# A change to a kernel

A Trainium2 kernel in raw Bass. Each change is traced through the code before it is run; then its result is given, and at the end why.

## The inputs

From the reference program:

~~~python
D_MODEL = 1024
BATCH = 1
SEQ = 1024
DEPTH = 2
N_MEM = 256
EPS = 1e-6
CHUNK = 64
CONV_W = 4
GLA_HEADS = 4
GLA_DK = 64
GLA_DV = 128
GLA_KEY = GLA_HEADS * GLA_DK
GLA_VAL = GLA_HEADS * GLA_DV
GLA_GATE_RANK = 16
GLA_GATE_NORM = 16.0
LRU_WIDTH = D_MODEL // 2
LRU_BLOCKS = 4
LRU_BLOCK = LRU_WIDTH // LRU_BLOCKS
LRU_C = 8.0
AB_IN = 2 * GLA_KEY + 2 * GLA_VAL + GLA_GATE_RANK + 2 * LRU_WIDTH
AB_MIX = GLA_VAL + LRU_WIDTH
GDN_HEADS = 8
GDN_DK = 128
GDN_DV = 128
GDN_KEY = GDN_HEADS * GDN_DK
GDN_VAL = GDN_HEADS * GDN_DV
GDN_CONV_CH = 2 * GDN_KEY + GDN_VAL
GDN_IN = GDN_CONV_CH + GDN_VAL + 2 * GDN_HEADS
XA_HEADS = 4
XA_DH = D_MODEL // XA_HEADS
D_FF = 4 * D_MODEL
N_EVEN = (DEPTH + 1) // 2
N_ODD = DEPTH // 2
kernel_name = "hybrid_gla_rglru_gdn_memxattn_block"
F32 = jnp.float32
~~~

The reference program's inputs, by name, type and shape:

~~~text
x: float32 [1, 1024, 1024]
mem: float32 [1, 256, 1024]
mix_pre_g: float32 [2, 1024]
mix_post_g: float32 [2, 1024]
ab_w_in: float32 [1, 1024, 2576]
gla_gk_w2: float32 [1, 16, 256]
gla_gk_b: float32 [1, 256]
gla_norm_g: float32 [1, 128]
lru_conv_w: float32 [1, 4, 512]
lru_conv_b: float32 [1, 512]
lru_w_a: float32 [1, 4, 128, 128]
lru_b_a: float32 [1, 512]
lru_w_x: float32 [1, 4, 128, 128]
lru_b_x: float32 [1, 512]
lru_lambda: float32 [1, 512]
ab_w_out: float32 [1, 1024, 1024]
gdn_w_in: float32 [1, 1024, 4112]
gdn_conv_w: float32 [1, 4, 3072]
gdn_a_log: float32 [1, 8]
gdn_dt_bias: float32 [1, 8]
gdn_norm_g: float32 [1, 128]
gdn_w_out: float32 [1, 1024, 1024]
xa_pre_g: float32 [2, 1024]
xa_mem_g: float32 [2, 1024]
xa_post_g: float32 [2, 1024]
xa_w_q: float32 [2, 1024, 1024]
xa_w_kv: float32 [2, 1024, 2048]
xa_w_o: float32 [2, 1024, 1024]
mlp_pre_g: float32 [2, 1024]
mlp_post_g: float32 [2, 1024]
mlp_w1: float32 [2, 1024, 4096]
mlp_w2: float32 [2, 4096, 1024]
~~~

## The kernel

This version passes the check below. Parts that the changes do not touch are left out, as marked.

~~~python
from contextlib import ExitStack
import concourse.bass as bass
from concourse import mybir
F32 = mybir.dt.float32
F32R = mybir.dt.float32r
U8 = mybir.dt.uint8
ALU = mybir.AluOpType
ACT = mybir.ActivationFunctionType
AX_X = mybir.AxisListType.X
ds = bass.ds
P = 128
D = 1024
# ... lines 13 to 17 left out
NCH = SEQ // CH
LEVELS = 7
# ... lines 20 to 66 left out
        self.slot, self.prev, self.nth, self.after, self.lag = [], [], [], [], []
# ... lines 68 to 143 left out
def build(nc, xT, memT, wstream, lru_w, gk_w2, pvec_in, consts_in, masks_in, outT):
# ... lines 145 to 147 left out
    with ExitStack() as ctx:
# ... lines 149 to 162 left out
        masks = place("masks", 124416, [P, 2 * LEVELS + 2, P], U8)
# ... lines 164 to 170 left out
        ps = ctx.enter_context(nc.psum_tensor("ps", [P, 8, HALF], F32))
# ... lines 172 to 174 left out
        DIAG, COMPACT, CAUSAL = LEVELS, LEVELS + 1, 2 * LEVELS + 1
# ... lines 176 to 187 left out
        def bank(b, n=1):
# ... lines 189 to 224 left out
        xa_s, xa_t, xa_v, xa_max, xa_exp, xa_norm, xa_pt, xa_o = (
            sem(f"xa_{k}") for k in ("scores", "transposed", "weighted", "max", "exp", "norm", "pt", "out"))
# ... lines 227 to 253 left out
        inv = range(LEVELS - 1)
# ... lines 255 to 264 left out
        pdve = [Steps(sem(f"gdn_prep_dve{g}"), "m sc mn vb z at " + " ".join(f"z{n}" for n in inv)) for g in range(2)]
# ... lines 266 to 298 left out
        def halves(ap, level):
            half = CH >> (level + 1)
# ... lines 301 to 363 left out
        def _(pool):
            def gla_decays(c):
# ... lines 366 to 368 left out
                for level in range(LEVELS):
                    b_lo, b_up = halves(b, level)
                    e_lo, e_up = halves(e[:, level], level)
# ... lines 372 to 374 left out
                    if level == 3:
# ... lines 376 to 381 left out
            def gla_operands(c):
# ... lines 383 to 386 left out
                for level in range(LEVELS):
                    if level == 4:
                        pool.wait_ge(gexp.sem, gexp.at("b", c))
                    e_lo, e_up = halves(e[:, level], level)
                    tt(e_lo, e_lo, halves(k, level)[0], ALU.mult)
                    last = tt(e_up, e_up, halves(q, level)[1], ALU.mult)
                    if level == 3:
# ... lines 394 to 432 left out
        def _(eng):
# ... lines 434 to 661 left out
            def mixer0():
# ... lines 663 to 720 left out
                    eng.wait_ge(gstate.sem, gstate.at("S", c - 1))
# ... lines 722 to 731 left out
                def output_rms(c):
                    eng.wait_ge(o_stat, c + 1)
                    link(A(sq[:], bank(6), ACT.Ln, scale=1.0 / P, bias=eps_col))
                    A(bank(6), sq[:], ACT.Exp, scale=-0.5).then_inc(o_rstd, 1)
# ... lines 736 to 746 left out
                for c in range(NCH):
# ... lines 748 to 763 left out
                    if c:
                        output_rms(c - 1)
# ... lines 766 to 772 left out
                output_rms(NCH - 1)
# ... lines 774 to 779 left out
            def mixer1():
# ... lines 781 to 816 left out
                beta = small[:, 64:128].rearrange("p (c h) -> p c h", c=NCH)
                ba = unit(9)[:, 0:128].rearrange("p (c k) -> p c k", c=NCH)
                A(beta, ba[:, :, 0:GDN_H], ACT.Sigmoid).then_inc(ba_sig, 1)
                eng.wait_ge(ba_x, 1)
                A(unit(9)[:, 192:256], unit(9)[:, 128:192], ACT.Abs).then_inc(ba_sig, 1)
                eng.wait_ge(ba_sig, 2)
                A(unit(9)[:, 192:256], unit(9)[:, 192:256], ACT.Exp, scale=-1.0)
                A(unit(9)[:, 256:264], pvec[:, COL["gdn_a_log"]:COL["gdn_a_log"] + 8], ACT.Exp).then_inc(ba_exp, 1)
                body(1)
                link.loop(GDN_H - 3, 0, lambda i: body(2, i))
                count["split"] += 4 * (GDN_H - 4)
                body(7)
                def in_dram(kind):
                    done = 16 + 32 * GDN_H
                    eng.wait_ge(stored[kind in (1, 2)], done - 16 if kind in (0, 1) else done)
                def load(kind, g, c):
                    eng.dma_start(hd(kind, g), qkvz[kind, 4 * g:4 * g + 4, :, ds(c * CH, CH)].rearrange("h p n -> p h n")) \
                        .then_inc(loaded[g][kind], 16)
                def loads(g, p):
                    eng.wait_ge(pdve[g].sem, pdve[g].at("at", p - 1))
                    eng.wait_ge(ppool[g].sem, ppool[g].at("qg", p - 1))
                    eng.wait_ge(fpe[g].sem, fpe[g].at("ks", p - 1))
                    for kind in (1, 0, 2):
                        load(kind, g, p)
                def key_squares(g, p):
                    eng.wait_ge(pdve[g].sem, pdve[g].at("sc", p - 1))
                    eng.wait_ge(ppe[g].sem, ppe[g].at("kt", p))
                    for k in range(4):
                        A(hd(14, g)[:, k, :], gb(g, 1)[:, k * P:(k + 1) * P], ACT.Square,
                          accum_out=gs[g]["rk"][:, k:k + 1])
                    eng.wait_ge(ppool[g].sem, ppool[g].at("kd", p - 1))
                    pact[g].done(A(un(7, g), gb(g, 1), ACT.Copy), "kc", p)
                def query_squares(g, p):
                    eng.wait_ge(fdve[g].sem, fdve[g].at("sv", p - 1))
                    eng.wait_ge(ppe[g].sem, ppe[g].at("qt", p))
                    for k in range(4):
                        last = A(hd(8, g)[:, k, :], gb(g, 2)[:, k * P:(k + 1) * P], ACT.Square,
                                 accum_out=gs[g]["sq"][:, k:k + 1])
                    pact[g].done(last, "sq")
                def norms(g, p):
                    link(A(gs[g]["rk"], gs[g]["rk"], ACT.Ln, bias=eps_col))
                    pact[g].done(A(gs[g]["rk"], gs[g]["rk"], ACT.Exp, scale=-0.5), "rk")
                def state_decay(g, p):
                    eng.wait_ge(fdve[g].sem, fdve[g].at("sv", p - 1))
                    eng.wait_ge(ppool[g].sem, ppool[g].at("qg", p - 1))
                    eng.wait_ge(pdve[g].sem, pdve[g].at("m", p))
                    pact[g].done(A(un(4, g), gb(g, 0), ACT.Exp), "eg")
                def decay(g, p):
                    pact[g].done(A(un(6, g), un(6, g), ACT.Exp), "E")
                def token_decay(g, p):
                    pact[g].done(A(gs[g]["egt"], gs[g]["g"], ACT.Exp), "gt")
                def new_values(g, c):
                    eng.wait_ge(fpe[g].sem, fpe[g].at("vn", c))
                    fact[g].done(A(un(16, g), gb(g, 3), ACT.Copy), "vn")
                def output_squares(g, c):
                    eng.wait_ge(fpe[g].sem, fpe[g].at("o", c))
                    for k in range(4):
                        last = A(hd(14, g)[:, k, :], gb(g, 3)[:, k * P:(k + 1) * P], ACT.Square,
                                 accum_out=gs[g]["oss"][:, k:k + 1])
                    fact[g].done(last, "osq")
                def output_rms(g, c):
                    eng.wait_ge(fdve[g].sem, fdve[g].at("ss", c))
                    link(A(gs[g]["ro"], gs[g]["oss"], ACT.Ln))
                    oact[g].done(A(gs[g]["ro"], gs[g]["ro"], ACT.Exp, scale=-0.5), "ro")
                def result_hi(g, c):
                    eng.wait_ge(odve[g].sem, odve[g].at("res", c))
                    met()
                    oact[g].done(A(act[:, 4 * g:4 * g + 4, 0, ds(c * CH, CH)], hd(19, g), ACT.Copy), "hi")
                def level(g, p, n):
                    eng.wait_ge(ppe[g].sem, ppe[g].at(f"q{n}", p))
                    if n == LEVELS - 2:
                        copy = A(Qt[g], gb(g, 0)[:, 0:P].rearrange("p (m n) -> p m n", m=2), ACT.Copy)
                    else:
                        copy = A(Qc[g], ps[:, 4 * g:4 * g + 2, 0:64].rearrange("p t (m n) -> p t m n", m=2), ACT.Copy)
                    pact[g].done(copy, f"q{n}")
                    eng.wait_ge(ppe[g].sem, ppe[g].at(f"t{n}", p))
                    pact[g].done(A(Xc[:, 2 * g:2 * g + 2, :], gb(g, 2)[:, 0:2 * P].rearrange("p (m n) -> p m n", m=2),
                                   ACT.Copy), f"t{n}")
                def diagonal(g, p):
                    for r, at in T64:
# ... lines 897 to 906 stand in the diff
                        level(*inverse, 1)
                    if prep:
                        state_decay(*prep)
                    if fin:
                        new_values(*fin)
                    if prep:
                        decay(*prep)
                    if inverse:
                        level(*inverse, 2)
                    if prep:
                        norms(*prep)
                        token_decay(*prep)
                        query_squares(*prep)
                    if inverse and not (isinstance(inverse[1], int) and inverse[1] == NCH - 1):
                        loads(inverse[0], inverse[1] + 1)
                    if inverse:
                        level(*inverse, 3)
                        level(*inverse, 4)
                    if old:
                        result_hi(*old)
                    if fin:
                        output_squares(*fin)
# ... lines 929 to 936 stand in the diff
                nc.scalar.preload_act_table_set("natural_log_exp_and_others")
                for kind in (1, 0, 2):
                    in_dram(kind)
                    for g in range(2):
                        load(kind, g, 0)
# ... lines 942 to 947 stand in the diff
                output_rms(1, NCH - 1)
                result_hi(1, NCH - 1)
                split_hi(plan.at["out1"][0] + 3)
            for s in (gexp, gqd, gev, gout, *pact, *fact, *oact):
                s.credit(eng)
            for t in range(KT):
                eng.dma_start(hres[:, t, :], xT[:, t, :]).then_inc(x_tile_in[t], 16)
            eng.dma_start(unit(10), lru_w).then_inc(lruw_in, 16)
            eng.dma_start(small[0:16, 0:256], gk_w2).then_inc(lruw_in, 16)
            eng.dma_start(unit(14, 2), masks_in.rearrange("p m n -> p (m n)")).then_inc(mask_in, 16)
            eng.wait_ge(const_in, 32)
            eng.wait_ge(cols_set, 2)
            for n in range(3):
                split_hi(n)
            first_parts()
            nc.scalar.preload_act_table_set("natural_log_exp_and_others")
            link(A(small[:, 284:288], pvec[:, COL["lru_lambda"]:COL["lru_lambda"] + 4], ACT.Abs))
            A(small[:, 284:288], small[:, 284:288], ACT.Exp, scale=-1.0).then_inc(lam_exp, 1)
            first_rstd()
            mixer0()
            for layer in range(2):
                if layer:
                    mixer1()
                mixer_out(layer)
                attention(layer)
                mlp(layer)
        @block.vector
        def _(eng):
            V = nc.vector
            TT, TS, STT = V.tensor_tensor, V.tensor_scalar, V.scalar_tensor_tensor
            link = Chain(eng, dve_chain)
            count = {"sq": 0, "adds": 0, "normed": 0, "split": 0}
            def met():
                eng.sem_inc(dve_waits, 1)
            def split_lo(n, before=0):
                assert n == count["split"], n
                count["split"] += 1
                s = plan.slot[n]
                eng.wait_ge(w_hi, before + (n + 1))
                TT(wlo[s][:], wraw[s][:], whi[s][:].bitcast(F32), ALU.subtract).then_inc(w_split, 1)
            def splits(u, before=0):
                for n in plan.splits(u):
                    if n >= count["split"]:
                        split_lo(n, before)
            def add_square(e, first, src=None):
                count["sq"] += 1
                if first:
                    return
                eng.wait_ge(sq_done, count["sq"])
                eng.wait_ge(sq_used, count["adds"])
                count["adds"] += 1
                TT(uh(SSQ, e), uh(SSQ, e), sq[:] if src is None else src, ALU.add).then_inc(sq_used, 1)
            def pre_square(t, e):
                add_square(e, t == 0, uh(t % 2, e))
            def normalised(k):
                eng.wait_ge(rstd_ready, k)
            def chain(b, e, post, k0, pre, pre_k0, before):
                normalised(norm_no(b, POST_B if e else POST_A))
                stage = ("xq0", "mlp0", "mix1", "xq1", "mlp1", None)[b]
                def normed(t):
                    count["normed"] += 1
                    STT(out=uh(t, e), in0=uh(t, e), scalar=col(post, k0 + t), in1=uh(RSTD, e), op0=ALU.mult,
                        op1=ALU.mult).then_inc(normed_done, 1)
                def lo(t):
                    eng.wait_ge(hi_ready, READY[stage] + 8 * e + t + 1)
                    STT(out=ph(t, 1, e), in0=hh(t, e), scalar=col(pre, pre_k0 + t), in1=ph(t, 0, e).bitcast(F32),
                        op0=ALU.mult, op1=ALU.subtract).then_inc(act_ready, 1)
                normed(0)
                first = count["normed"]
                for t in range(KT):
                    before(t)
                    if t < KT - 1:
                        normed(t + 1)
                    eng.wait_ge(normed_done, first + t)
                    TT(hh(t, e), hh(t, e), uh(t, e), ALU.add).then_inc(h_new, 1)
                    if stage and t:
                        lo(t - 1)
                if stage:
                    lo(KT - 1)
            def pre_sums(b, e):
# ... lines 1028 to 1309 left out
            def mixer0():
# ... lines 1311 to 1372 left out
                def first_decays(c):
                    e, b = gla["E"][c % 2], work[:, 16:18, c * CH:(c + 1) * CH]
                    for level in range(LEVELS):
                        b_lo, b_up = halves(b, level)
                        e_lo, e_up = halves(e[:, level], level)
# ... lines 1378 to 1380 left out
                        if level == 3:
# ... lines 1382 to 1459 left out
            def mixer1():
# ... lines 1461 to 1535 left out
                def differences(g, p):
# ... lines 1537 to 1539 left out
                    pdve[g].done(STT(out=un(6, g), in0=un(6, g), scalar=-1.0, in1=un(6, g), op0=ALU.mult, op1=ALU.min), "m")
# ... lines 1541 to 1543 left out
                def factors(g, p):
# ... lines 1545 to 1547 left out
                    pdve[g].done(TT(gs[g]["nbeg"], gs[g]["nb"], gs[g]["egt"], ALU.mult), "sc")
                def values_(g, p):
                    on_pe(ppe[g], "vt", p)
                    pdve[g].done(TT(hd(9, g), heads_of(gb(g, 2)), over(gs[g]["brk"], P), ALU.mult), "vb")
                def matrix(g, p):
# ... lines 1553 to 1556 left out
                    pdve[g].done(last, "mn")
                def seed(g, p):
                    on_pe(ppe[g], "z", p)
                    met()
                    at = (LEVELS - 2) % 2 * 64
                    pairs = masks[:, COMPACT + (LEVELS - 2) // 2, at:at + 64]
                    pdve[g].done(V.copy_predicated(Zc[:, 4 * g:4 * g + 4, :], every(pairs, 4),
                                                   gb(g, 1)[:, 0:256].rearrange("p (h n) -> p h n", h=4)), "z")
                def scores(g, p):
                    on_pool(ppool[g], "LT", p)
                    on_pe(ppe[g], "qk", p)
                    pdve[g].done(TT(un(11, g), gb(g, 2), un(5, g), ALU.mult), "at")
                def level(g, p, n):
                    lv = LEVELS - 2 - n
                    w = 32 if lv else 64
                    on_pe(ppe[g], f"x{n}", p)
                    met()
                    for o in range(2):
                        hs = slice(4 * g + o, 4 * g + 4, 2)
                        data = gb(g, o)[:, 0:2 * w]
                        if lv:
                            new = upper(Zc[:, hs, :], lv)
                            at = (lv - 1) % 2 * 64
                            mask = upper(masks[:, COMPACT + (lv - 1) // 2, at:at + 64].unsqueeze(1), lv) \
                                .to_broadcast(list(new.shape))
                            copy = V.copy_predicated(new, mask, data.rearrange("p (m n t) -> p m n t", m=2,
                                                                               t=new.shape[3]))
                        else:
                            copy = V.tensor_copy(heads(13)[0:64, hs, 64:P], data[0:64].rearrange("p (m n) -> p m n", m=2))
                    pdve[g].done(copy, f"z{n}")
                def rhs(g, c):
                    on_pe(fpe[g], "ks", c)
                    for k in range(4):
                        last = STT(out=hd(9, g)[:, k, :], in0=gb(g, 3)[:, k * P:(k + 1) * P],
                                   scalar=gs[g]["nbeg"][:, k:k + 1], in1=hd(9, g)[:, k, :], op0=ALU.mult, op1=ALU.add)
                    fdve[g].done(last, "r")
                def next_scalars(g, c):
                    fdve[g].done(scalars(g, c if isinstance(c, int) and c == NCH - 1 else c + 1), "st")
                def kept_scalars(g, c):
                    TS(gs[g]["eq"], gs[g]["sq"], EPS * P, EPS * EPS * P, ALU.mult, ALU.add)
                    fdve[g].done(V.tensor_copy(gs[g]["egs"], last_column(4, g)), "sv")
                def state(g, c):
                    on_pe(fpe[g], "o", c)
                    for k in range(4):
                        s = hd(15, g)[:, k, :]
                        last = STT(out=s, in0=s, scalar=gs[g]["egs"][:, k:k + 1], in1=gb(g, 0)[:, k * P:(k + 1) * P],
                                   op0=ALU.mult, op1=ALU.add)
                    fdve[g].done(last, "s")
                def output_squares(g, c):
                    on_act(fact[g], "osq", c)
                    fdve[g].done(STT(out=gs[g]["oss"], in0=gs[g]["oss"], scalar=1.0 / P, in1=gs[g]["eq"], op0=ALU.mult,
                                     op1=ALU.add), "ss")
                def output_scaled(g, c):
                    on_act(oact[g], "ro", c)
                    odve[g].done(TT(hd(19, g), heads_of(gb(g, 3)), over(gs[g]["ro"], P), ALU.mult), "o2")
                def result(g, c):
                    on_pe(ope[g], "ot", c)
                    eng.wait_ge(loaded[g][3], 16 * c + 16)
                    odve[g].done(STT(out=un(19, g), in0=gb(g, 3), scalar=col("gdn_norm_g"), in1=un(3, g), op0=ALU.mult,
                                     op1=ALU.mult), "res")
                def result_lo(g, c):
                    on_act(oact[g], "hi", c)
                    odve[g].done(TT(act[:, 4 * g:4 * g + 4, 1, ds(c * CH, CH)], hd(19, g),
                                    act[:, 4 * g:4 * g + 4, 0, ds(c * CH, CH)].bitcast(F32), ALU.subtract), "lo")
                def slot(inverse, old, fin, prep):
                    if inverse:
                        level(*inverse, 0)
                    if prep:
                        differences(*prep)
                    if old:
                        output_scaled(*old)
                    if inverse:
                        level(*inverse, 1)
                    if prep:
                        identity(*prep)
                    if inverse:
                        rhs(*inverse)
                        level(*inverse, 2)
                    if prep:
                        factors(*prep)
                        matrix(*prep)
                    if inverse:
                        level(*inverse, 3)
                    if old:
                        result(*old)
                    if prep:
                        values_(*prep)
                    if inverse:
# ... lines 1645 to 1662 stand in the diff
                        result_lo(*old)
                for g in range(2):
                    scalars(g, 0).then_inc(gdn_first, 1)
                gdn_slots(link, slot, 8)
                output_scaled(0, NCH - 1)
                result(0, NCH - 1)
                state(1, NCH - 1)
                output_squares(1, NCH - 1)
                result_lo(0, NCH - 1)
                output_scaled(1, NCH - 1)
                result(1, NCH - 1)
                result_lo(1, NCH - 1)
                split_lo(plan.at["out1"][0] + 3)
            for s in (gsel, gstate, *pdve, *fdve, *odve):
                s.credit(eng)
            eng.wait_ge(const_in, 32)
            for n in range(3):
                split_lo(n)
            first_lo()
            eng.wait_ge(mask_in, 16)
            link(V.tensor_copy(masks[:], unit(14, 2).rearrange("p (m n) -> p m n", n=P)))
            decay_rates()
            mixer0()
            for layer in range(2):
                if layer:
                    mixer1()
                mixer_out(layer)
                attention(layer)
                mlp(layer)
        @block.tensor
        def _(eng):
            mm, tr = nc.tensor.matmul, nc.tensor.transpose
            link = Chain(eng, None)
            def met():
                eng.sem_inc(pe_waits, 1)
            def of_act(kt, hl, e):
                return act[:, kt, hl, E[e]]
            def of_hid(kt, hl, e):
                return hid[:, kt, hl, E[e]]
            def of_mem(kt, hl, e):
                return memhl[:, hl, kt * N_MEM:(kt + 1) * N_MEM]
            def units(pairs, e, rhs=of_act, kts=KT, first=0, width=HALF, ready=None, after=None, i=0, di=0):
                for kt in range(kts):
                    if ready:
                        eng.wait_ge(*ready(kt))
                    for n, u in pairs:
                        if kt == 0:
                            eng.wait_ge(w_split, 2 * MLP_T * i + (n + 1))
                            if plan.need[u] >= 0:
                                eng.wait_ge(evac, di * i + (plan.need[u] + 1))
                        s, at = plan.slot[n], first + kt * P
                        for hl, xp in ((0, 0), (0, 1), (1, 0)):
                            last = mm(out_of(u)[:, 0:width], (wlo if hl else whi)[s][:, at:at + P], rhs(kt, xp, e),
                                      start=kt == hl == xp == 0, stop=kt == kts - 1 and hl == 1)
                        if kt == kts - 1:
                            last.then_inc(unit_done, 1)
                    if after and kt in after:
                        after[kt]()
            def both_halves(n, u, i=0):
                eng.wait_ge(w_split, 4 * i + (n + 1))
                if plan.need[u] >= 0:
                    eng.wait_ge(evac, 4 * i + (plan.need[u] + 1))
                s = plan.slot[n]
                for kt in range(KT):
                    for hl, xp in ((0, 0), (0, 1), (1, 0)):
                        for e in range(2):
                            last = mm(out_of(u)[:, E[e]], (wlo if hl else whi)[s][:, kt * P:(kt + 1) * P],
                                      act[:, kt, xp, E[e]], start=kt == hl == xp == 0, stop=kt == KT - 1 and hl == 1)
                last.then_inc(unit_done, 1)
            def first_pair(n, u):
                eng.wait_ge(w_split, n + 2)
                for kt in range(KT):
                    eng.wait_ge(act_ready, kt + 1)
                    for j in range(2):
                        for hl, xp in ((0, 0), (0, 1), (1, 0)):
                            for e in range(2):
                                last = mm(out_of(u + j)[:, E[e]],
                                          (wlo if hl else whi)[plan.slot[n + j]][:, kt * P:(kt + 1) * P],
                                          act[:, kt, xp, E[e]], start=kt == hl == xp == 0,
                                          stop=kt == KT - 1 and hl == 1)
# ... lines 1743 to 1806 left out
            def attention(layer):
# ... lines 1808 to 1813 left out
                def scores(i):
                    h, e = HEADS[i]
                    eng.wait_ge(evac, u + 2 * i + 2)
                    if i == 0:
                        eng.wait_ge(v_ready, 4 * (layer + 1))
                    else:
                        eng.wait_ge(xa_exp, k8 + i)
                    if i == 1:
                        eng.wait_ge(rstd_ready, norm_no(b, PRE_B))
                    for j in range(4):
                        for d in range(XA_T):
                            last = mm(bank(4, 2)[:, j * N_MEM:(j + 1) * N_MEM], uh(10 + i % 2, d)[:, j * P:(j + 1) * P],
                                      kk[:, XA_T * h + d, :], start=d == 0, stop=d == 1)
                    last.then_inc(xa_s, 1)
# ... lines 1828 to 1849 left out
                def two(i):
                    weighted(i)
                    scores(i + 1)
                first_half(f"xq{layer}", b, [{3: lambda: scores(0)}, {3: pre_b, KT - 1: lambda: two(0)}])
# ... lines 1854 to 1905 left out
            def mixer0():
# ... lines 1907 to 1934 left out
                def pair(c, p):
# ... lines 1936 to 1942 left out
                    for lv in range(2):
                        level = 2 * p + lv
                        for h in range(GLA_H):
                            par, hp = h % 2, h // 2
                            rows = slice(64 * par, 64 * par + 64)
                            lhs = e[rows, level, hp, :] if level < DIAG else work[rows, 14 + hp, at]
                            rhs = e[rows, level, hp, :] if level < DIAG else work[rows, 12 + hp, at]
# ... lines 1950 to 1954 left out
                    eng.wait_ge(gstate.sem, gstate.at("S", c - 1))
# ... lines 1956 to 1960 left out
                    eng.wait_ge(gstate.sem, gstate.at("S", c - 1))
# ... lines 1962 to 1964 left out
                    for h in range(GLA_H):
                        par, hp = h % 2, h // 2
                        o = bank(6)[:, h * CH:(h + 1) * CH]
                        mm(o, gla["S"][:, h, :], gla["QE"][c % 2][:, hp, :], start=True, stop=False)
                        last = mm(o, gla["vtok"][:, h, :], gla["AT"][c % 2][:, 2 * par + hp, :], start=False, stop=True)
                    gfin.done(last, "o")
                    if c == NCH - 1:
                        return
                    for h in range(GLA_H):
                        par, hp = h % 2, h // 2
                        last = mm(ps[64 * par:64 * par + 64, 5, W2 + hp * P:W2 + (hp + 1) * P],
                                  gla["ktok"][:, hp, 64 * par:64 * par + 64], gla["vtok"][:, h, :], start=True,
                                  stop=True)
                    gfin.done(last, "s")
                def gate(c, kts):
                    n, u = ng + c // 2, ug + c
                    s = plan.slot[n]
                    if kts[0] == 0:
                        eng.wait_ge(w_split, n + 1)
                        if c:
                            eng.wait_ge(sig_done, c)
                    for kt in kts:
                        for hl, xp in ((0, 0), (0, 1), (1, 0)):
                            last = mm(out_of(u), (wlo if hl else whi)[s][:, kt * P:(kt + 1) * P], act[:, kt, xp, E[c % 2]],
                                      start=kt == hl == xp == 0, stop=kt == KT - 1 and hl == 1)
                    if kts[-1] == KT - 1:
                        last.then_inc(unit_done, 1)
                gate(0, range(KT))
                eng.wait_ge(evac, ub + 8)
                for c in range(NCH + 1):
                    more = c + 1 < NCH
                    if c < NCH:
                        pair(c, 0)
                        pair(c, 1)
                    if c:
                        output(c - 1)
                    if c < NCH:
                        pair(c, 2)
                        if more:
                            gate(c + 1, (0, 1, 2, 3))
                        token_major(c)
                        if c:
                            output_stat(c - 1)
                        pair(c, 3)
                        if more:
                            gate(c + 1, (4, 5, 6, 7))
            def mixer1():
                first_half("mix1", 2, [None, {3: lambda: stat(2, PRE_B)}])
                n0, u0 = plan.at["mix1b"]
                for k in range(3):
                    both_halves(n0 + k, u0 + k)
                eng.wait_ge(evac, u0 + 1)
                transposes(heads_of(bank(4, 2)), heads(7), NCH).then_inc(ba_t, 1)
                for k in range(3, 9):
                    both_halves(n0 + k, u0 + k)
                eng.wait_ge(ba_g, 1)
                mm(bank(6)[:, 0:64], tri, unit(9)[:, 512:576], start=True, stop=True).then_inc(ba_cum, 1)
                def head(i):
                    for k in range(9, 13):
                        both_halves(n0 + k, u0 + k, i)
                link.loop(GDN_H - 3, 0, head)
                def on(steps, name, i):
                    eng.wait_ge(steps.sem, steps.at(name, i))
                K, R, M, AT, Z, S, VN, KD, QG = (heads(t) for t in (1, 9, 10, 11, 13, 15, 16, 17, 18))
                def each(out, lhs, rhs, g, start=True, stop=True):
                    for h in H[g]:
                        last = mm(out[:, (h % 4) * P:(h % 4 + 1) * P], lhs[:, h, :], rhs[:, h, :], start=start, stop=stop)
                    return last
                def turned(out, src, g):
                    for h in H[g]:
                        last = tr(out[:, (h % 4) * P:(h % 4 + 1) * P], src[:, h, :], ident)
                    return last
                def decays(g, p):
                    if isinstance(p, int) and p == 0:
                        eng.wait_ge(gdn_first, g + 1)
                    else:
                        on(fdve[g], "st", p - 1)
                    on(pdve[g], f"z{LEVELS - 2}", p - 1)
                    for k in range(4):
                        last = mm(gb(g, 0)[:, k * P:(k + 1) * P], gs[g]["g"][:, k:k + 1].to_broadcast([P, P]), ident,
# ... lines 2045 to 2050 stand in the diff
                    eng.wait_ge(loaded[g][0], 16 * p + 16)
                    ppe[g].done(turned(gb(g, 2), heads(0), g), "qt")
                def raw_values(g, p):
                    eng.wait_ge(loaded[g][2], 16 * p + 16)
                    on(pact[g], "sq", p)
                    ppe[g].done(turned(gb(g, 2), heads(2), g), "vt")
                def gram(g, p):
                    on(pact[g], "kc", p)
                    ppe[g].done(each(gb(g, 1), K, K, g), "g")
                def scores(g, p):
                    on(pdve[g], "vb", p)
                    ppe[g].done(each(gb(g, 2), K, heads(0), g), "qk")
                def seed(g, p):
                    on(pdve[g], "mn", p)
                    met()
                    for h in H[g]:
                        for r, at in T64:
                            last = mm(gb(g, 1)[r, 64 * (h % 4):64 * (h % 4) + 64], M[r, h, at], ident[r, at], start=True,
                                      stop=True)
                    ppe[g].done(last, "z")
                def state_keys(g, c):
                    on(fdve[g], "s", c - 1)
                    on(odve[g], "o2", c - 1)
                    fpe[g].done(each(gb(g, 3), K, S, g), "ks")
                def new_values(g, c):
                    on(fdve[g], "r", c)
                    on(pact[g], "zd", c)
                    on(pdve[g], f"z{LEVELS - 2}", c)
                    on(odve[g], "res", c - 1)
                    fpe[g].done(each(gb(g, 3), Z, R, g), "vn")
                def state_update(g, c, more=True):
                    on(fact[g], "vn", c)
                    on(ppool[g], "kd", c)
                    if more:
                        on(pact[g], "eg", c + 1)
                    fpe[g].done(each(gb(g, 0), KD, VN, g), "su")
                def output(g, c, first):
                    on(fdve[g], "s", c - 1)
                    for h in H[g][first:first + 2]:
                        o = gb(g, 3)[:, (h % 4) * P:(h % 4 + 1) * P]
                        mm(o, QG[:, h, :], S[:, h, :], start=True, stop=False)
                        last = mm(o, AT[:, h, :], VN[:, h, :], start=False, stop=True)
                    if first:
                        fpe[g].done(last, "o")
                def output_transposes(g, c):
                    on(odve[g], "o2", c)
                    if not (isinstance(c, int) and c == NCH - 1):
                        on(fdve[g], "r", c + 1)
                    ope[g].done(turned(gb(g, 3), heads(19), g), "ot")
                def products(g, n):
                    lv = LEVELS - 2 - n
                    for m in range(2):
                        for t, (r, at) in enumerate(T64):
                            for o, (ro, _) in enumerate(T64):
                                h = 4 * g + 2 * m + o
                                if lv:
                                    last = mm(gb(g, t)[ro, 32 * m:32 * m + 32], M[r, h, at],
                                              upper(Zc[r, h:h + 1, :], lv)[:, 0], start=True, stop=True)
                                elif t:
                                    last = mm(gb(g, 0)[ro, 64 * m:64 * m + 64], M[r, h, 0:64], Zc[r, h, :], start=True,
                                              stop=True)
                    return last
                def updates(g, n):
                    lv = LEVELS - 2 - n
                    for m in range(2):
                        for t, (r, at) in enumerate(T64):
                            for o, (ro, _) in enumerate(T64):
                                if lv:
                                    last = mm(gb(g, o)[r, 32 * m:32 * m + 32], Xc[ro, 2 * g + m, at], Qc[g][ro, t, m, :],
                                              start=True, stop=True)
                                elif not t:
                                    last = mm(gb(g, o)[r, 64 * m:64 * m + 64], Xc[ro, 2 * g + m, at], Qt[g][ro, m, :],
                                              start=True, stop=True)
                    return last
                def level(g, p, n, between):
                    on(pdve[g], f"z{n - 1}" if n else "z", p)
                    if n == 0:
                        on(fdve[g], "s", p - 1)
                    met()
                    ppe[g].done(products(g, n), f"q{n}")
                    if n == 0:
                        on(pdve[g], "at", p)
                    for m in range(2):
                        first = 4 * g + 2 * m
                        last = tr(gb(g, 2)[:, P * m:P * m + P], flat(Zc[:, first:first + 2, :]), ident)
                    ppe[g].done(last, f"t{n}")
                    between()
                    on(pact[g], f"t{n}", p)
                    met()
                    ppe[g].done(updates(g, n), f"x{n}")
                def slot(inverse, old, fin, prep):
# ... lines 2142 to 2145 left out
                    def valued():
                        if fin:
                            new_values(*fin)
# ... lines 2149 to 2151 left out
                    def turned_outputs():
                        if old:
                            output_transposes(*old)
                        if prep:
                            raw_values(*prep)
                    def rest():
                        if fin:
                            output(*fin, 2)
                    def scored():
                        if prep:
                            scores(*prep)
                    for n, between in zip(inv, (raw, valued, squared, turned_outputs, rest, scored)):
                        if inverse:
                            level(*inverse, n, between)
# ... lines 2166 to 2169 left out
                        if n == 1 and inverse:
                            state_keys(*inverse)
                        if n == 2 and fin:
                            state_update(*fin, more=prep)
                        if n == 3 and fin:
                            output(*fin, 0)
                        if n == 4 and prep:
                            seed(*prep)
# ... lines 2178 to 2181 left out
                for g in range(2):
                    on(odve[g], "lo", NCH // 2 - 1)
                on(odve[0], "res", NCH - 1)
# ... lines 2185 to 2192 left out
                for g in range(2):
                    on(odve[g], "lo", NCH - 1)
# ... lines 2195 to 2206 left out
def host_arrays(x):
# ... lines 2208 to 2248 left out
    for level in range(LEVELS):
        half = P >> (level + 1)
# ... lines 2251 to 2255 left out
    compact += [np.zeros((P, P), bool)] * (LEVELS - 1 - len(compact))
# ... lines 2257 to 2275 left out
~~~

## The check

Each version is built for the chip and then run in the instruction-level simulator with its race detector on. The run must end, and the outputs must be finite and agree with the reference within bounds. A version can fail by a data race, a semaphore race, a deadlock, NaN or inf, wrong values, a read of memory that it has not written, or a refusal by the build. The simulator fills memory that was never written with NaN and refuses most reads of bytes that still belong to an earlier tile.

## Change 1, to the kernel above

~~~diff
--- before.py
+++ after.py
@@ -897,10 +897,12 @@
                         copy = A(heads(13)[r, 4 * g:4 * g + 4, at], Zc[r, 4 * g:4 * g + 4, :], ACT.Copy)
                     pact[g].done(copy, "zd")
                 def slot(inverse, old, fin, prep):
+                    if inverse:
+                        level(*inverse, 0)
+                    if old:
+                        output_rms(*old)
                     if fin:
                         load(3, *fin)
-                    if inverse:
-                        level(*inverse, 0)
                     if prep:
                         key_squares(*prep)
                     if inverse:
@@ -929,8 +931,6 @@
                     if inverse:
                         level(*inverse, 5)
                         diagonal(*inverse)
-                    if fin:
-                        output_rms(*fin)
                     if not prep:
                         for k in range(3):
                             split_hi(plan.at["out1"][0] + k)
@@ -942,6 +942,7 @@
                 in_dram(3)
                 gdn_slots(link, slot, 4)
                 load(3, 1, NCH - 1)
+                output_rms(0, NCH - 1)
                 new_values(1, NCH - 1)
                 result_hi(0, NCH - 1)
                 output_squares(1, NCH - 1)
@@ -1645,18 +1646,16 @@
                         level(*inverse, 4)
                     if fin:
                         state(*fin)
+                    if prep:
+                        seed(*prep)
+                        scores(*prep)
                     if inverse:
+                        level(*inverse, 5)
                         next_scalars(*inverse)
                         kept_scalars(*inverse)
-                    if prep:
-                        seed(*prep)
-                    if inverse:
-                        level(*inverse, 5)
                     if fin:
                         output_squares(*fin)
-                    if prep:
-                        scores(*prep)
-                    else:
+                    if not prep:
                         for k in range(3):
                             split_lo(plan.at["out1"][0] + k)
                     if old:
@@ -2045,6 +2044,7 @@
                                   start=True, stop=True)
                     ppe[g].done(last, "grow")
                 def raw_keys(g, p):
+                    on(pdve[g], f"z{LEVELS - 2}", p - 1)
                     eng.wait_ge(loaded[g][1], 16 * p + 16)
                     ppe[g].done(turned(gb(g, 1), heads(1), g), "kt")
                 def raw_queries(g, p):
~~~

### Trace

1. Diff, in order.
- ACT `slot`: `level(*inverse, 0)` goes first, then new `output_rms(*old)`, then `load(3, *fin)`. Touches `oss`, `ro`, `oact`, `loaded[g][3]`, unit 3.
- ACT slot end: `output_rms(*fin)` removed, with its wait on `fdve "ss"`.
- ACT tail: `output_rms(0, NCH - 1)` added before `new_values(1, NCH - 1)`.
- DVE `slot`: `seed`, `scores` of prep now precede `level(*inverse, 5)`; `next_scalars`, `kept_scalars` follow it. Touches `z`, `at`, `z5`, `st`, `sv`.
- PE `raw_keys`: new wait on `z5` of p-1 before writing `gb(g, 1)`.

2. Slot roles. The body of `gdn_slots` is left out. The DVE tail treats (0, NCH-1) as old and (1, NCH-1) as fin. The last slot is thus inverse (1,7), fin (0,7), old (1,6) if NCH is 8. A middle slot is inverse (0,c), fin (1,c-1), old (0,c-1), prep (1,c).

3. Is each `ro` produced once, in time? Result (0,3) gets `ss` at the end of its fin slot, and its `ro` now follows ACT level 0 of the next. DVE there runs level 0, `differences`, then `output_scaled(*old)`, which waits for `ro`. ACT level 0 needs `q0` and `t0`; PE needs `z`, `s` and `at`, all given by DVE in the preceding slot. No cycle. (0,7) leaves the last slot unfinished and the added tail call gives it; (1,7) keeps its own tail call.

4. Per-group order in `oact`: ro(c), then `result_hi` hi(c) later in the same slot, then ro(c+1). Tail: ro(0), hi(0), ro(1), hi(1). Names keep their order. Chain links per slot pair on ACT: two from `norms`, two from `output_rms`, four in all, matching `gdn_slots(link, slot, 4)`.

5. Can `load(3)` overwrite unit 3 under a reader? For fin (1,c-1) the previous printed reader is `result` of (1,c-2), old in the preceding slot. ACT `result_hi` there waited for `res`, and its queue position is still ahead of the load.

6. Deadlock in the new DVE order? DVE `seed` needs PE `seed`, issued after level 4 and waiting for `mn`. DVE `scores` needs `qk`; PE issues it in `scored`, between t5 and x5, after `on(pdve[g], "vb", p)`. PE enters level 5 on `z4`, already signalled. So qk is reached without z5, and x5 then needs only ACT `t5`. DVE level 5 follows. The Pool code for `LT` is left out; no printed line makes it need z5.

7. What did "at after z5" protect? PE level 0 waits for `at`, and its `between` can write banks just inverted. DVE level 5 reads `gb(g, 0)` and `gb(g, 1)`. The old DVE order made `at` imply z5; the new one does not. `raw_keys` writes `gb(g, 1)`, and the added `on(pdve[g], f"z{LEVELS - 2}", p - 1)` restores that edge. `decays` writes `gb(g, 0)` and has its own waits for `st` and z5. `raw_queries` writes bank 2, last read by ACT for `t5`, which PE awaited before x5. At p = 0 the new wait has the same form as the one in `decays`.

8. Do earlier `seed` and `scores` overwrite live data? `scores` writes `un(11, g)`, read by PE `output(*fin)` of that same group; DVE `state(*fin)` comes first and waits for `o`. `seed` writes Zc of that group; ACT `diagonal` read it one slot earlier, PE `new_values` waits for `zd`, and `o` follows. PE writes the group's banks 1 and 2 again only after `z` and `at`.

9. Does ACT lose an order by dropping the late `ss` wait? `key_squares` waits for `sc` and `kt`; `query_squares` and `state_decay` wait for `sv`. `token_decay` reads `g` after the `m` wait in `state_decay`, and DVE signals m after `next_scalars`. `level` waits for q and t. All have direct edges.

10. Same-engine reads on VectorE: the Trainium skill's VectorE page says a DRAIN does not make a read-after-write safe. `state` reads `egs` from `kept_scalars`. In the last slot `sv`(0,7) precedes `ss`(1,6); ACT waits for that ss in `output_rms(*old)`, then feeds t1 and on to PE and `o`. In the tail ACT waits for `ss`(0,7) before `vn`(1,7), which PE needs ahead of the work DVE state awaits. Moving `kept_scalars` past level 5 keeps it before `ss`. Its inputs `sq` and unit 4 stay intact, since their next writers wait for `sv`.

11. Weighing: operands, shapes and arithmetic are unchanged, and the steps above find the needed orders kept, so refusal, NaN and wrong values have no likely source. The riskiest access is the `raw_keys` write to `gb(g, 1)` against the DVE level 5 read, closed by the added z5 wait. Residual doubt sits in the unseen Pool and `gdn_slots` lines. The forecast is a pass.

Verdict before the run: it passes the check (chance of passing: 86 in 100).

### Result

The version passed the check. It also gave the right result on a Trainium2 chip.

## Why change 1 passed

A near version failed with a data race:

~~~text
PsumBankConflict: PSUM bank conflict (core 0): PE WRITE(ps) and the earlier DVE READ(ps) both use PSUM bank 1, partitions 0-31, and nothing orders them: the earlier instruction is DVE instruction #1198 and engine PE is only synchronized with DVE instructions through #1196.
Prior Instruction I-5823 : DVE TensorCopy out=[dt.float32@work_69_set+13504:[[20480, 64], [256, 2], [1, 64]]] in=[dt.float32@ps_set+512:[[4096, 64], [1, 128]]]  update:S[gdn_prep_dve0]++1
[cut]
~~~

From that version to this one:

~~~diff
--- before.py
+++ after.py
@@ -2045,4 +2045,5 @@
                     ppe[g].done(last, "grow")
                 def raw_keys(g, p):
+                    on(pdve[g], f"z{LEVELS - 2}", p - 1)
                     eng.wait_ge(loaded[g][1], 16 * p + 16)
                     ppe[g].done(turned(gb(g, 1), heads(1), g), "kt")
~~~

The moved DVE lines put `scores(*prep)`, which signals `at`, ahead of `level(*inverse, 5)`. Before, PE's wait on `at` in the next slot's level 0 also meant that the other group's last DVE reads of `gb(g, 0)` and `gb(g, 1)` were done. After the move it covers only what DVE issued up to `scores`. `raw_keys` then turns new keys into `gb(g, 1)` with only `loaded[g][1]` as its own wait.

The added `on(pdve[g], f"z{LEVELS - 2}", p - 1)` restores the edge directly; `decays` already had the same wait for `gb(g, 0)`.

The near version lacks just that line. Its message names a DVE TensorCopy reading `ps_set+512`, bank 1, 64 partitions by 128 elements, updating `gdn_prep_dve0`. That matches the `V.tensor_copy` of `level` 5 for group 0 with `o` = 1. PE was synchronized only through #1196, short of #1198. The PE write is given only as a write to bank 1; the one-line difference makes it `raw_keys`.

The deciding rule stands in the message and in the Trainium skill's PSUM page: two engines on one bank and quadrant must be ordered, and the chip does not arbitrate. A chip run of the near version is not run.

The trace in hindsight. The forecast was right. Step 7 decided it: it found the implied order lost from `at` and the added wait that replaces it.

Step 10 is false in "In the last slot `sv`(0,7) precedes `ss`(1,6)". By step 2 the last slot is inverse (1,7), fin (0,7), so it gives `sv`(1,7) and `ss`(0,7); `sv`(0,7) and `ss`(1,6) belong to the slot before. The order of that pair holds.

Step 2 inferred the slot roles with `gdn_slots` left out and took NCH as 8. Step 6 left the Pool's `LT` open, and step 7 leaned on the unprinted body of `raw`. The pass shows no deadlock or reported race in that schedule.

To carry over. When a signal is moved ahead of other work on its engine, list the cross-engine accesses that were ordered only because the signal came after that work, and check that each PSUM bank's next writer on another engine is still ordered after the last reader, by a wait for it or by one that implies it.
